# A change to a kernel

A Trainium2 kernel in Tile for eight cores. Each change is traced through the code before it is run; then its result is given, and at the end why.

## The inputs

From the reference program:

~~~python
D_MODEL = 1024
BATCH = 1
SEQ = 1024
DEPTH = 1
NSA_HEADS = 8
NSA_KV_GROUPS = 2
NSA_HEAD_DIM = 64
NSA_REP = NSA_HEADS // NSA_KV_GROUPS
NSA_BRANCHES = 3
CMP_STRIDE = 16
CMP_BLOCK = 2 * CMP_STRIDE
CMP_HIDDEN = 2 * NSA_HEAD_DIM
SLC_BLOCK = 64
SLC_TOPK = 8
WINDOW = 512
Q_BLOCK = 128
RET_HEADS = 4
RET_HEAD_DIM = 128
RET_CHUNK = 128
N_BRANCH = 2
BRANCH_WIDTH = NSA_HEADS * NSA_HEAD_DIM
D_FF = -(-8 * D_MODEL // (3 * 256)) * 256
EPS = 1e-6
NEG_INF = -1e9
FORCE_BONUS = 1e4
Q_W = NSA_HEADS * NSA_HEAD_DIM
KV_W = NSA_BRANCHES * 2 * NSA_KV_GROUPS * NSA_HEAD_DIM
NSA_GATE_W = NSA_HEADS * NSA_BRANCHES
RET_W = 4 * RET_HEADS * RET_HEAD_DIM
MERGE_W = N_BRANCH * D_MODEL
N_IN = Q_W + KV_W + NSA_GATE_W + RET_W + MERGE_W
kernel_name = 'hybrid_nsa_retention_block'
_drawn_inputs = setup_float32
def setup_float32(seed: int = 0) -> dict:
    key = jax.random.key(0)
    ks = jax.random.split(key, 16)
    f32 = jnp.float32
    def nrm(k, shape, scale):
        return jax.random.normal(k, shape, f32) * scale
    def gain(k, shape):
        return 1.0 + 0.01 * jax.random.normal(k, shape, f32)
    L, dh = DEPTH, NSA_HEAD_DIM
    return {
        'x': jax.random.normal(ks[0], (BATCH, SEQ, D_MODEL), f32),
        'norm1_g': gain(ks[1], (L, D_MODEL)),
        'w_in': nrm(ks[2], (L, D_MODEL, N_IN), D_MODEL ** -0.5),
        'nsa_q_norm': gain(ks[3], (L, dh)),
        'nsa_k_norm': gain(ks[4], (L, NSA_BRANCHES, dh)),
        'cmp_pe': nrm(ks[5], (L, 2, CMP_BLOCK, dh), 0.1),
        'cmp_w1': nrm(ks[6], (L, 2, CMP_BLOCK, dh, CMP_HIDDEN), (CMP_BLOCK * dh) ** -0.5),
        'cmp_w2': nrm(ks[7], (L, 2, CMP_HIDDEN, dh), CMP_HIDDEN ** -0.5),
        'ret_gn_g': gain(ks[8], (L, RET_HEADS, RET_HEAD_DIM)),
        'w_branch': nrm(ks[9], (L, N_BRANCH, BRANCH_WIDTH, D_MODEL), BRANCH_WIDTH ** -0.5),
        'w_out': nrm(ks[10], (L, D_MODEL, D_MODEL), D_MODEL ** -0.5),
        'norm2_g': gain(ks[11], (L, D_MODEL)),
        'ffn_w_gate': nrm(ks[12], (L, D_MODEL, D_FF), D_MODEL ** -0.5),
        'ffn_w_up': nrm(ks[13], (L, D_MODEL, D_FF), D_MODEL ** -0.5),
        'ffn_w_down': nrm(ks[14], (L, D_FF, D_MODEL), D_FF ** -0.5),
    }
def setup_float32(seed=0):
    import zlib
    import numpy as np
    out = dict(_drawn_inputs(seed))
    spreads = {}
    factors = {'norm1_g': 6.837,
     'nsa_q_norm': 8.0,
     'nsa_k_norm': 8.0,
     'cmp_pe': 3.299,
     'ret_gn_g': 8.0,
     'norm2_g': 8.0}
    for name, (base, spread) in spreads.items():
        noise = np.random.default_rng([zlib.crc32(name.encode()), seed]).standard_normal(out[name].shape)
        drawn = base * np.exp(spread * noise) if base else spread * noise
        out[name] = jnp.asarray(drawn.astype(out[name].dtype))
    for name, factor in factors.items():
        out[name] = (out[name] * factor).astype(out[name].dtype)
    return out
def setup_inputs():
    return {k: jnp.asarray(v).astype(jnp.bfloat16) for k, v in setup_float32(0).items()}
~~~

## The kernel

This version passes the check below. Parts that the changes do not touch are left out, as marked.

~~~python
import numpy as np
import ml_dtypes
import concourse.bass as bass
from concourse import mybir
BF = mybir.dt.bfloat16
F32 = mybir.dt.float32
AF = mybir.ActivationFunctionType
OP = mybir.AluOpType
AX = mybir.AxisListType
NEG = -1e9
EPS = 1e-6
def input_shard_spec():
    return {"x": (None, ("core_a", "core_b", "hbm"), None)}
def _tables():
# ... lines 15 to 18 left out
    for pid in range(8):
        g, j, r = pid // 4, pid % 4, pid // 2
        gam = 1.0 - 2.0 ** (-5.0 - r)
        F = [np.stack([np.full(128, gam ** 128.0), (h2 == 0) * 1.0, (h2 == 1) * 1.0], 1)]
# ... lines 23 to 47 left out
        A = np.zeros((128, 4, 2, 32))
# ... lines 49 to 67 left out
def kernel(tc, ins, outs):
    from contextlib import ExitStack
    nc = tc.nc
    V, S, G, T = nc.vector, nc.scalar, nc.gpsimd, nc.tensor
# ... lines 72 to 86 left out
    with es:
        cst = es.enter_context(tc.sbuf_pool(name="cst", bufs=1, side="left"))
        per = es.enter_context(tc.sbuf_pool(name="per", bufs=1, side="right", reuse_waits="tile"))
        ps = es.enter_context(tc.psum_pool(name="ps", bufs=1))
        S.preload_act_table_set("natural_log_exp_and_others")
        ld = nc.sync.dma_start
        stream = []
        Sync = mybir.DependencyInfo(mybir.DependencyClass.Sync, mybir.DependencyReason.DATA)
        gate = []
        def sdma(out, in_):
            ins_ = ld(out=out, in_=in_)
            if gate:
                tc.add_manual_dep(ins_.ins, gate.pop().ins.name, Sync, reason="send first")
            if len(stream) >= 3:
                tc.add_manual_dep(ins_.ins, stream[-3].ins.name, Sync, reason="pace")
            stream.append(ins_)
# ... lines 103 to 106 left out
        rings = [(per, "w8", 9)]
        def w8(shape):
            p_, tag, n = rings[-1]
            return p_.tile(shape, BF, name=tag, tag=tag, bufs=n)
        def bank(tag="S"):
            return ps.tile([128, 512], F32, name=tag, tag=tag, bufs=2)
        def bankb(tag="tr"):
            return ps.tile([128, 1024], BF, name=tag, tag=tag, bufs=1)
        def bank1(tag="acc"):
            return ps.tile([128, 512], F32, name=tag, tag=tag, bufs=1)
        rab = cst.tile([128, 8, 32], F32, name="rab")
        rq = cst.tile([128, 8, 256], BF, name="rq")
        KT = [cst.tile([96, 1024], BF, name=f"KT{b}") for b in range(2)]
        vaug = cst.tile([128, 8, 194], BF, name="vaug")
# ... lines 121 to 125 left out
        cc = es2.enter_context(tc.collective(replica_groups=groups, shared_outs=[rab[:], rq[:], KTr[0], KTr[1], vaug[:], rret[:], rr[:], ry[:]], sems=7))
        a2a = "R p S f -> S p R f"
# ... lines 128 to 130 left out
        at_ = attp.__enter__()
        early = tc.sbuf_pool(name="early", bufs=1, side="right")
        ep = early.__enter__()
        g1B = ep.tile([128, 1024], BF, name="g1B")
        sdma(g1B[:], ins["norm1_g"][0].partition_broadcast(128))
        cbp = cst.tile([128, NP], BF, name="cbp")
        ld(out=cbp[:], in_=cpd[:, :])
        def wcols(c0, n):
            t_ = w8([128, 8, n])
            if n > 256:
                wdma(t_[:], win[:, :, c0:c0 + n])
# ... lines 142 to 147 stand in the diff
        ld(out=gq[:, 0:1], in_=ins["nsa_q_norm"][0].rearrange("(d o) -> d o", o=1))
# ... lines 149 to 161 stand in the diff
            ld(out=KT[b][64:96, :], in_=kad[:, 0:1024])
        ld(out=KC[64:96, :], in_=kad[:, 1024:1088])
        ld(out=QT[1][64:96].rearrange("p a b c d -> p (a b c d)"), in_=qad[ds(pid, 1), :, :].rearrange("o p c -> p (o c)"))
        cb = at_.tile([128, NB], BF, name="cb")
        sdma(cb[:], cbd[ds(pid, 1), :, :].rearrange("o p c -> p (o c)"))
        w2 = at_.tile([128, 2, 64], BF, name="w2")
        ld(out=w2[:], in_=ins["cmp_w2"][0].rearrange("v f d -> f v d"))
        kdec = cst.tile([128, 4], F32, name="kdec")
        ld(out=kdec[:], in_=kdd[:, :])
        cf = at_.tile([128, NF], F32, name="cf")
        ld(out=cf[:], in_=cfd[ds(pid, 1), :, :].rearrange("o p c -> p (o c)"))
        gn = cst.tile([128, 4], BF, name="gn")
        ld(out=gn[:], in_=ins["ret_gn_g"][0].rearrange("r e -> e r"))
# ... lines 175 to 181 left out
        Ainit = cb[:, 1148:1212]
        rowok = cf[:, 195:199]
        fold = cf[:, 199:327]
        ident = cbp[:, 0:128]
# ... lines 186 to 192 left out
        vmt = ep.tile([128, 8, 194], BF, name="vm")
        vm = vmt[:, :, 0:130].rearrange("p s (b d) -> p s b d", b=2)
# ... lines 195 to 197 left out
        def rs_(t_):
            S.activation(t_, t_, AF.Ln, bias=eps[0:t_.shape[0], :])
            S.activation(t_, t_, AF.Exp, scale=-0.5)
# ... lines 201 to 205 left out
        hT = cst.tile([128, 8, 128], BF, name="hT")
# ... lines 207 to 214 left out
        def rowproj(w, n, tag="Z"):
            pt = bank(tag)
            for k in range(8):
                T.matmul(pt[:, 0:n], lhsT=hT[:, k], rhs=w[:, k, 0:n], start=(k == 0), stop=(k == 7))
            return pt
        def colproj(pt, w, c):
            for k in range(8):
                T.matmul(pt[:, c * 128:(c + 1) * 128], lhsT=w[:, k, c * 128:(c + 1) * 128], rhs=hT[:, k], start=(k == 0), stop=(k == 7))
        kg = cst.tile([64, 3], F32, name="kg")
# ... lines 224 to 229 stand in the diff
        qsm = ep.tile([128, 8], F32, name="qsm")
        qh = ep.tile([128, 8, 64], BF, name="qh")
        S.activation(qsq[:], pqv, AF.Square, scale=0.125)
        V.tensor_reduce(qsm[:], qsq[:], AX.X, OP.add)
        rs_(qsm[:])
        pkvb = rowproj(wkv, 512)
        for n in range(2):
            V.tensor_tensor(qh[:, n * 4:n * 4 + 4], pqv[:, n * 4:n * 4 + 4], qsm[:, n * 4:n * 4 + 4].unsqueeze(2).to_broadcast([128, 4, 64]), OP.mult)
        pkv = pkvb[:].rearrange("p (b v g d) -> p b v g d", b=2, v=2, g=2)
# ... lines 239 to 247 stand in the diff
                for h2 in range(2):
                    c = hp * 2 + h2
                    T.transpose(tqs[gg][0:64, c * 128:(c + 1) * 128], qh[:, gg * 4 + h2 * 2 + hp, :], ident)
        qmv = qm[:].rearrange("p (g a b) (h i) -> p g a b h i", g=2, a=2, h=4)
        for jl in range(2):
            for gg in (1, 0):
                src = tqs[gg][0:64, 0:512].rearrange("p (h b i) -> p h b i", h=4, b=2)
# ... lines 255 to 271 stand in the diff
                src = tks[b][0:64, gg * 128:(gg + 1) * 128].unsqueeze(1).to_broadcast([64, 4, 128])
                if b:
                    S.activation(km[:, b, gg * 4:(gg + 1) * 4, :], src, AF.Copy, scale=kg[:, b + 1:b + 2])
                else:
                    V.tensor_scalar(km[:, b, gg * 4:(gg + 1) * 4, :], src, kg[:, b + 1:b + 2], None, OP.mult)
        nk = 0
# ... lines 278 to 324 stand in the diff
            wdma(t_[:], ins["w_branch"][0, n].rearrange("(k p) d -> p k d", p=128))
            wbr.insert(0, t_)
        wo = []
        for n in range(2):
            t_ = w8([128, 4, 1024])
# ... lines 330 to 336 stand in the diff
            return 4 if b < 5 else 2
        fgu = []
        def load_gu(n):
            b, i = n // 2, n % 2
            W = len_(b) * 128
# ... lines 342 to 355 stand in the diff
                        S.copy(rmv[:, :, hf, 0, :], src)
# ... lines 357 to 381 stand in the diff
            S.activation(ze[:], zc[:], AF.Exp, scale=-1.0)
            S.activation(ze[:], ze[:], AF.Ln, bias=one[:])
            if n == 0:
                S.activation(ze[:], ze[:], AF.Exp, scale=-1.0)
                G.tensor_tensor(ze[:], zc[:], ze[:], OP.mult)
                G.tensor_tensor(sgr[:], ze[:].rearrange("p (r c) -> p r c", r=4), gn[:].unsqueeze(2).to_broadcast([128, 4, 128]), OP.mult)
            else:
                S.activation(gz[:, (n - 1) * 4:n * 4].rearrange("p a b -> p (a b)"), ze[:], AF.Exp, scale=-1.0)
        A = at_.tile([128, 2, 4, 2, 32], BF, name="A")
        gt = at_.tile([128, 4, 2, 3], F32, name="gt")
        gtv = gt[:].rearrange("p s a b -> p s (a b)")
        rqv = rq[:].rearrange("p (s b) f -> p s b f", b=2)[:, :, ds((pid // 2) % 2, 1), :]
        def qt_copy(b):
            V.tensor_copy(QT[b][0:64].rearrange("p s a b i -> p s (a b i)"), rqv[0:64].rearrange("p s o f -> p s (o f)"))
        for b in (1, 0):
            V.tensor_copy(A[:, b].rearrange("p s h c -> p s (h c)"), Ainit.unsqueeze(1).to_broadcast([128, 4, 64]))
        gav = vaug[:].rearrange("p (s b) f -> p s b f", b=2)[:, :, ds((pid // 2) % 2, 1), :]
# ... lines 399 to 404 stand in the diff
            sgv = tg[:, 0:48].rearrange("p (s h c) -> p s h c", s=4, h=2)
            V.tensor_scalar(gtv, sgv[:, :, 0, :], hm0, None, OP.mult)
            V.scalar_tensor_tensor(gtv, sgv[:, :, 1, :], hm1, gtv, OP.mult, OP.add)
        ovb = cbp[0:63, 128:144]
        ya = at_.tile([128, 4, 2, 64], F32, name="ya")
        VC = at_.tile([64, 64], BF, name="VC")
        cm = at_.tile([128, 8], F32, name="cm")
        ce = at_.tile([128, 504], F32, name="ce")
# ... lines 413 to 419 stand in the diff
            hid = at_.tile([128, 2, 63], F32, name="hid")
            hv = hid0[:].rearrange("p (v a) n -> p v a n", a=2)
            V.tensor_tensor(hid[:], hv[:, :, 0, 0:63], hv[:, :, 1, 1:64], OP.add)
            ge = at_.tile([128, 2, 63], F32, name="ge")
            V.tensor_tensor(ge[:], hid[:], hid[:], OP.mult)
            V.tensor_scalar(ge[:], ge[:], 0.044715, 1.0, OP.mult, OP.add)
            V.tensor_tensor(ge[:], ge[:], hid[:], OP.mult)
            V.tensor_scalar(ge[:], ge[:], -2.0 * 0.7978845608028654, 43.0, OP.mult, OP.min)
            cs_["hid"], cs_["ge"] = hid, ge
        def cmp1b():
            ge = cs_["ge"]
            S.activation(ge[:], ge[:], AF.Exp)
            S.activation(ge[:], ge[:], AF.Ln, bias=one[:])
            S.activation(ge[:], ge[:], AF.Exp, scale=-1.0)
        def cmp1c():
            hg = at_.tile([128, 2, 63], BF, name="hg")
            V.tensor_tensor(hg[:], cs_["hid"][:], cs_["ge"][:], OP.mult)
            pc = bank1()
            for kv in range(2):
                T.matmul(pc[0:63, kv * 64:(kv + 1) * 64], lhsT=hg[:, kv, :], rhs=w2[:, kv, :], start=True, stop=True)
            cs_["pc"] = pc
        def cmp2a():
            pc = cs_["pc"]
            kcs = at_.tile([64, 1], F32, name="kcs")
            kcj = at_.tile([64, 64], F32, name="kcj")
            S.activation(kcj[0:63, :], pc[0:63, 0:64], AF.Square, scale=0.125, accum_out=kcs[0:63, :])
            rs_(kcs[0:63, :])
            kch = at_.tile([64, 64], BF, name="kch")
            V.tensor_scalar(kch[0:63, :], pc[0:63, 0:64], kcs[0:63, :], None, OP.mult)
            V.tensor_copy(VC[0:63, :], pc[0:63, 64:128])
            cs_["kch"] = kch
        def cmp3():
            tkc = bankb()
            T.transpose(tkc[0:64, 0:63], cs_["kch"][0:63, :], ident[0:63, 0:63])
            V.tensor_scalar(KC[0:64, 0:63], tkc[0:64, 0:63], kg[:, 0:1], None, OP.mult)
        def cmp4a():
            pS = bank("T")
            for s in range(4):
                for hp in range(2):
                    c = (s * 2 + hp) * 63
                    T.matmul(pS[:, c:c + 63], lhsT=QT[1][0:66, s, hp], rhs=KC[0:66, 0:63], start=True, stop=False)
                    T.matmul(pS[:, c:c + 63], lhsT=ident, rhs=cmask[:, s], start=False, stop=True)
            pSv = pS[:, 0:504].rearrange("p (a n) -> p a n", a=8)
            V.tensor_reduce(cm[:], pSv, AX.X, OP.max)
            V.tensor_tensor(cev, pSv, cm[:].unsqueeze(2).to_broadcast([128, 8, 63]), OP.subtract)
        def cmp4b():
            S.activation(ce[:], ce[:], AF.Exp)
        def cmp4c():
            V.tensor_reduce(cm[:], cev, AX.X, OP.add)
            V.reciprocal(cm[:], cm[:])
            V.tensor_tensor(cm[:].rearrange("p (s h) -> p s h", s=4), cm[:].rearrange("p (s h) -> p s h", s=4), rowok.unsqueeze(2).to_broadcast([128, 4, 2]), OP.mult)
            cp = at_.tile([128, 8, 64], BF, name="cp")
            V.tensor_tensor(cp[:, :, 0:63], cev, cm[:].unsqueeze(2).to_broadcast([128, 8, 63]), OP.mult)
            cs_["cp"] = cp
        def cmp5():
            tPs = [bankb(), bank("Z")[:].bitcast(BF)]
            for n in range(2):
                for a in range(4):
                    T.transpose(tPs[n][0:63, a * 128:(a + 1) * 128], cs_["cp"][:, n * 4 + a, 0:63], ident)
            for n in range(2):
                (S.copy if n else V.tensor_copy)(PTc[0:63, 2 * n:2 * n + 2].rearrange("p a b c d -> p (a b c d)"), tPs[n][0:63, 0:512])
        def cmp6a():
            pI = bank("Z")
            for s in range(4):
                for hp in range(2):
                    T.matmul(pI[:, s * 16:(s + 1) * 16], lhsT=PTc[0:63, s, hp], rhs=ovb, start=(hp == 0), stop=(hp == 1))
# ... lines 486 to 492 stand in the diff
            irep = at_.tile([128, 4, 16], F32, name="irep")
            for s in range(4):
                V.max(out=t8[:, s], in_=imp[:, s])
            for s in range(4):
                V.match_replace(out=irep[:, s], in_to_replace=t8[:, s], in_values=imp[:, s], imm_value=-3e38)
            V.tensor_tensor(imp[:], imp[:], irep[:], OP.is_equal)
            V.tensor_scalar(A[:, 0, :, :, 3:19], imp[:].unsqueeze(2).to_broadcast([128, 4, 2, 16]), NEG, None, OP.mult)
# ... lines 500 to 508 left out
        def aug_write(b, s0, s1):
            tA = bankb()
            for s in range(s0, s1):
                for hp in range(2):
                    c = (s * 2 + hp) * 128
                    T.transpose(tA[64:96, c:c + 128], A[:, b, s, hp, :], ident)
            S.copy(QT[b][64:96, s0:s1].rearrange("p a b c d -> p (a b c d)"), tA[64:96, s0 * 256:s1 * 256])
        yT = cst.tile([128, 8, 128], BF, name="yT")
        pm = at_.tile([128, 2, 4, 2, 4], F32, name="pm")
        def kgroups(b, s):
            return list(range(0, s + 1)) if b == 0 else list(range(max(0, s - 2), s + 1))
        def mask_of(b, s, kq):
            return 0 if kq == s else (1 if (b == 1 and kq == s - 2) else None)
        def max_group(b, s, m):
            kq = kgroups(b, s)[m]
            K = 83 if b == 0 else 67
            pt = bank("S")
            mk = mask_of(b, s, kq)
            for hp in range(2):
                T.matmul(pt[:, hp * 256:(hp + 1) * 256], lhsT=QT[b][0:K, s, hp], rhs=KT[b][0:K, kq * 256:(kq + 1) * 256], start=True, stop=(mk is None))
                if mk is not None:
                    T.matmul(pt[:, hp * 256:(hp + 1) * 256], lhsT=ident, rhs=mrow[mk], start=False, stop=True)
# ... lines 531 to 537 stand in the diff
            K = 83 if b == 0 else 67
            if m == 0:
                PTs[b, s] = at_.tile([128, 4, 2, 256], BF, name="PT", tag="PT", bufs=3)
            pt = bank("T")
            mk = mask_of(b, s, kq)
            for kt in range(2):
                T.matmul(pt[:, kt * 256:(kt + 1) * 256], lhsT=KT[b][0:K, kq * 256 + kt * 128:kq * 256 + (kt + 1) * 128], rhs=QT[b][0:K, s], start=True, stop=(mk is None))
                if mk is not None:
                    T.matmul(pt[:, kt * 256:(kt + 1) * 256], lhsT=ident, rhs=mT[mk][:, kt, :].unsqueeze(1).to_broadcast([128, 4, 64]), start=False, stop=True)
            S.activation(PTs[b, s][:, m].rearrange("p a b -> p (a b)"), pt[:], AF.Exp)
        def att_pv(b, s):
# ... lines 549 to 551 left out
            for hp in range(2):
                for m, kq in enumerate(kgs):
                    for kt in range(2):
                        T.matmul(po[:, hp * 65:(hp + 1) * 65], lhsT=PT[:, m, kt, hp * 128:(hp + 1) * 128], rhs=vaug[:, kq * 2 + kt, b * 65:(b + 1) * 65],
                                 start=(m == 0 and kt == 0), stop=(m == len(kgs) - 1 and kt == 1))
            pov = po[:, 0:130].rearrange("p (h d) -> p h d", h=2)
            cd = at_.tile([128, 2], F32, name="cd", tag="cd", bufs=2)
            V.reciprocal(cd[:], pov[:, :, 64])
            V.tensor_tensor(cd[:], cd[:], gt[:, s, :, b + 1], OP.mult)
            if b == 1:
                V.tensor_tensor(ya[:, s], pov[:, :, 0:64], cd[:].unsqueeze(2).to_broadcast([128, 2, 64]), OP.mult)
# ... lines 563 to 580 stand in the diff
        st = at_.tile([128, 8, 128], F32, name="st")
        stb = at_.tile([128, 8, 128], BF, name="stb")
        qdT = at_.tile([128, 8, 128], BF, name="qdT")
        kr = at_.tile([128, 8, 128], BF, name="kr")
        def ret1():
            G.tensor_tensor(qdT[:], rv4[:, :, 0, :], qdB.unsqueeze(1).to_broadcast([128, 8, 128]), OP.mult)
            tk = bankb()
            for c in range(8):
                T.transpose(tk[:, c * 128:(c + 1) * 128], rv4[:, c, 1, :], ident)
            S.copy(kr[:].rearrange("p a b -> p (a b)"), tk[:])
        rst = []
        def ret2a():
            for n in range(2):
                pt = bank("Z")
                rst.append(pt)
                for c in range(n * 4, min(n * 4 + 4, 7)):
                    T.matmul(pt[:, (c % 4) * 128:(c % 4 + 1) * 128], lhsT=kr[:, c], rhs=rv4[:, c, 3, :], start=True, stop=True)
        def ret2b():
            for c in range(7):
                src = rst[c // 4][:, (c % 4) * 128:(c % 4 + 1) * 128]
                if c == 0:
                    V.tensor_copy(st[:, 1], src)
                else:
                    V.scalar_tensor_tensor(st[:, c + 1], st[:, c], gC, src, OP.mult, OP.add)
            G.tensor_copy(stb[:, 1:8], st[:, 1:8])
        ret_at = []
        def ret3(n):
            pt = bank("Z")
            for c in range(4):
                T.matmul(pt[:, c * 128:(c + 1) * 128], lhsT=rv4[:, n * 4 + c, 1, :], rhs=rv4[:, n * 4 + c, 0, :], start=True, stop=True)
            at = at_.tile([128, 4, 128], BF, name="at", tag="at", bufs=2)
            V.tensor_tensor(at[:], pt[:].rearrange("p (c i) -> p c i", c=4), DT.unsqueeze(1).to_broadcast([128, 4, 128]), OP.mult)
            ret_at.append(at)
        def ret4(n):
# ... lines 615 to 621 left out
            if n == 1:
                inc = cc.remote_dma_broadcast_einops(rr[:], oT[:], remote_sem=cc.sems[5], rearrange=a2a)
                cc.wait_inc(cc.sems[5], inc, acquire=[rr[:]])
        yr = cst.tile([128, 4, 128], BF, name="yr")
        yrf = yr[:].rearrange("p a b -> p (a b)")
        yc = cst.tile([128, 512], F32, name="yc")
        yR = cst.tile([128, 4, 128], BF, name="yR")
        def gn1():
            rv = rr[:].rearrange("p (r h) f -> p r h f", h=2)
            V.tensor_tensor(yr[:], rv[:, :, 0], rv[:, :, 1], OP.add)
# ... lines 632 to 640 stand in the diff
            S.activation(yrs[:], pv[:], AF.Ln, bias=eps[:])
            S.activation(yrs[:], yrs[:], AF.Exp, scale=-0.5)
            V.tensor_tensor(yc[:], yc[:], yrs[:], OP.mult)
            V.tensor_tensor(yR[:].rearrange("p a b -> p (a b)"), yc[:], sgr[:].rearrange("p a b -> p (a b)"), OP.mult)
        def free_early():
# ... lines 646 to 790 stand in the diff
            pt = bank("Z")
            for k in range(8):
                T.matmul(pt[:], lhsT=mx[:, k], rhs=wo[k // 4][:, k % 4, n * 512:(n + 1) * 512], start=(k == 0), stop=(k == 7))
            V.tensor_tensor(x2[:, n * 512:(n + 1) * 512], x_t[:, n * 512:(n + 1) * 512], pt[:], OP.add)
            junk = lp.tile([128, 512], BF, name="junk2", tag="junk2", bufs=1)
            S.activation(junk[:], x2[:, n * 512:(n + 1) * 512], AF.Square, scale=1.0 / 32, accum_out=x2s[:, n:n + 1])
        r2 = lp.tile([128, 1], F32, name="r2")
        V.tensor_tensor(r2[:], x2s[:, 0:1], x2s[:, 1:2], OP.add)
# ... lines 799 to 826 left out
        every = [per.tile([128, 8, 512], BF, name="w8", tag="w8", bufs=9) for n in range(2)]
        orr = outs[0][0].rearrange("(r p) d -> p r d", p=128)
        for n in range(2):
# ... lines 830 to 836 left out
            with tc.collective(replica_groups=groups, shared_outs=[every[n][:]], sems=1) as c2:
                (sem,) = c2.sems
                inc = c2.remote_dma_broadcast_einops(every[n][:], ot[:], remote_sem=sem, repeat="R p f -> S p R f")
                c2.wait_inc(sem, inc, acquire=[every[n][:]])
            for hf in range(2):
                nc.sync.dma_start(out=orr[:, hf * 4:(hf + 1) * 4, n * 512:(n + 1) * 512], in_=every[n][:, hf * 4:(hf + 1) * 4, :])
~~~

## The check

Each version is built for the chip and then run in the instruction-level simulator with its race detector on. The run must end, and the outputs must be finite and agree with the reference within bounds. A version can fail by a data race, a semaphore race, a deadlock, NaN or inf, wrong values, a read of memory that it has not written, or a refusal by the build. The simulator fills memory that was never written with NaN and refuses most reads of bytes that still belong to an earlier tile. Tile gives a tile its slot at its first write; tiles of one tag take their slots in the order in which the code first writes them, while other ready work may be reordered; a deadlock over slots is found when the kernel is built.

## Change 1, to the kernel above

~~~diff
--- before.py
+++ after.py
@@ -142,6 +142,13 @@
             else:
                 sdma(t_[:], win[:, :, c0:c0 + n])
             return t_
+        wc = wcols(512, 256)
+        pe = ep.tile([32, 2, 64], BF, name="pe")
+        ld(out=pe[:], in_=ins["cmp_pe"][0].rearrange("v l d -> l v d"))
+        w1 = w8([128, 32, 128])
+        for kv in range(2):
+            for lh in range(2):
+                sdma(w1[kv * 64:(kv + 1) * 64, lh * 16:(lh + 1) * 16], ins["cmp_w1"][0, kv].rearrange("l d f -> d l f")[:, lh * 16:(lh + 1) * 16])
         wq = wcols(0, 512)
         wkv = wcols(768, 512)
         gq = cst.tile([64, 4], BF, name="gq")
@@ -149,13 +156,6 @@
         ld(out=gq[:, 1:4], in_=ins["nsa_k_norm"][0].rearrange("b d -> d b"))
         wzg = ep.tile([128, 8, 24], BF, name="wzg")
         ld(out=wzg[:], in_=win[:, :, 1280:1304])
-        wc = wcols(512, 256)
-        pe = ep.tile([32, 2, 64], BF, name="pe")
-        ld(out=pe[:], in_=ins["cmp_pe"][0].rearrange("v l d -> l v d"))
-        w1 = w8([128, 32, 128])
-        for kv in range(2):
-            for lh in range(2):
-                sdma(w1[kv * 64:(kv + 1) * 64, lh * 16:(lh + 1) * 16], ins["cmp_w1"][0, kv].rearrange("l d f -> d l f")[:, lh * 16:(lh + 1) * 16])
         QT = [at_.tile([96, 4, 2, 2, 64], BF, name=f"QT{b}") for b in range(2)]
         KC = at_.tile([96, 64], BF, name="KC")
         for b in (1, 0):
@@ -224,6 +224,33 @@
         V.tensor_scalar(kg[:], gq[:, 1:4], 0.125, None, OP.mult)
         V.tensor_tensor(kg[:], kg[:], gq[:, 0:1].to_broadcast([64, 3]), OP.mult)
         wr = [wcols(1304, 512)]
+        cs_ = {}
+        pc_ = bank("Z")
+        for gg in range(2):
+            for kv in range(2):
+                for k in range(8):
+                    T.matmul(pc_[kv * 64:(kv + 1) * 64, gg * 128:(gg + 1) * 128], lhsT=wc[:, k, kv * 128 + gg * 64:kv * 128 + gg * 64 + 64], rhs=hT[:, k], start=(k == 0), stop=(k == 7))
+        tpe = bankb()
+        for kv in range(2):
+            T.transpose(tpe[kv * 64:(kv + 1) * 64, 0:32], pe[:, kv, :], ident[0:32, 0:32])
+        peT = ep.tile([128, 32], F32, name="peT")
+        V.tensor_copy(peT[:], tpe[:, 0:32])
+        kvp = ep.tile([128, 2, 16, 16], BF, name="kvp")
+        for part in range(2):
+            V.tensor_tensor(kvp[:, part], pc_[:, 0:256].rearrange("p (c l) -> p c l", l=16), peT[:, part * 16:(part + 1) * 16].unsqueeze(1).to_broadcast([128, 16, 16]), OP.add)
+        pts = [bank("T"), bank("T")]
+        for kv in range(2):
+            for part in range(2):
+                for l in range(16):
+                    c = part * 16
+                    T.matmul(pts[kv][:, c:c + 16], lhsT=w1[kv * 64:(kv + 1) * 64, part * 16 + l, :], rhs=kvp[kv * 64:(kv + 1) * 64, part, :, l], start=(l == 0), stop=(l == 15))
+        hab = ep.tile([128, 8, 4, 8], F32, name="hab")
+        for kv in range(2):
+            pv_ = pts[kv][:, 0:32].rearrange("p (a g c) -> p a g c", a=2, g=2)
+            for gg in range(2):
+                S.copy(hab[:, gg * 4:(gg + 1) * 4, kv * 2:kv * 2 + 2], pv_[:, :, gg, :].unsqueeze(1).to_broadcast([128, 4, 2, 8]))
+        n1 = cc.remote_dma_broadcast_einops(rab[:], hab[:].rearrange("p s a c -> p s (a c)"), remote_sem=cc.sems[3], rearrange=a2a)
+        cc.wait_inc(cc.sems[3], n1, acquire=[rab[:]])
         pq = rowproj(wq, 512)
         qsq = ep.tile([128, 8, 64], F32, name="qsq")
         pqv = pq[:].rearrange("p (h d) -> p h d", d=64)
@@ -239,9 +266,6 @@
         kh = ep.tile([128, 2, 2, 64], BF, name="kh")
         ksq = ep.tile([128, 2, 2, 64], F32, name="ksq")
         ksm = ep.tile([128, 2, 2], F32, name="ksm")
-        S.activation(ksq[:], pkv[:, :, 0], AF.Square, scale=0.125)
-        V.tensor_reduce(ksm[:], ksq[:], AX.X, OP.add)
-        rs_(ksm[:])
         tqs = [bank(t_)[:].bitcast(BF) for t_ in ("S", "S")]
         for gg in range(2):
             for hp in range(2):
@@ -255,17 +279,15 @@
                 (V.tensor_copy if gg else S.copy)(qmv[0:64, gg, :, jl], src[:, :, jl, :].unsqueeze(1).to_broadcast([64, 2, 4, 64]))
         n2 = cc.remote_dma_broadcast_einops(rq[0:64], qm[0:64], remote_sem=cc.sems[0], rearrange=a2a)
         cc.wait_inc(cc.sems[0], n2, acquire=[rq[0:64]])
-        pc_ = bank("Z")
-        for gg in range(2):
-            for kv in range(2):
-                for k in range(8):
-                    T.matmul(pc_[kv * 64:(kv + 1) * 64, gg * 128:(gg + 1) * 128], lhsT=wc[:, k, kv * 128 + gg * 64:kv * 128 + gg * 64 + 64], rhs=hT[:, k], start=(k == 0), stop=(k == 7))
+        S.activation(ksq[:], pkv[:, :, 0], AF.Square, scale=0.125)
+        V.tensor_reduce(ksm[:], ksq[:], AX.X, OP.add)
+        rs_(ksm[:])
         V.tensor_tensor(kh[:], pkv[:, :, 0], ksm[:].unsqueeze(3).to_broadcast([128, 2, 2, 64]), OP.mult)
         tks = [bank("T")[:].bitcast(BF) for b in range(2)]
+        pzg = rowproj(wzg, 24, "S")
         for gg in range(2):
             for b in (1, 0):
                 T.transpose(tks[b][0:64, gg * 128:(gg + 1) * 128], kh[:, b, gg, :], ident)
-        pzg = rowproj(wzg, 24, "S")
         km = ep.tile([64, 2, 8, 128], BF, name="km")
         for gg in range(2):
             for b in (1, 0):
@@ -278,47 +300,29 @@
         for b in (1, 0):
             nk += cc.remote_dma_broadcast_einops(KTr[b], km[:, b], remote_sem=cc.sems[1], rearrange=a2a)
         cc.wait_inc(cc.sems[1], nk, acquire=[KTr[0], KTr[1]])
-        sg = ep.tile([128, 24], F32, name="sg")
-        V.tensor_scalar(sg[:], pzg[:, 0:24], -1.0, 80.0, OP.mult, OP.min)
-        S.activation(sg[:], sg[:], AF.Exp)
-        tpe = bankb()
-        for kv in range(2):
-            T.transpose(tpe[kv * 64:(kv + 1) * 64, 0:32], pe[:, kv, :], ident[0:32, 0:32])
-        peT = ep.tile([128, 32], F32, name="peT")
-        V.tensor_copy(peT[:], tpe[:, 0:32])
-        V.tensor_scalar(sg[:], sg[:], 1.0, None, OP.add)
-        sgb = ep.tile([128, 24], BF, name="sgb")
-        with nc.allow_low_precision("gates"):
-            V.reciprocal(sgb[:], sg[:])
-        tg = bankb()
-        for gg in range(2):
-            T.transpose(tg[64:76, gg * 128:(gg + 1) * 128], sgb[:, gg * 12:(gg + 1) * 12], ident)
-        kvp = ep.tile([128, 2, 16, 16], BF, name="kvp")
-        for part in range(2):
-            V.tensor_tensor(kvp[:, part], pc_[:, 0:256].rearrange("p (c l) -> p c l", l=16), peT[:, part * 16:(part + 1) * 16].unsqueeze(1).to_broadcast([128, 16, 16]), OP.add)
-        for gg in range(2):
-            S.copy(vm[:, gg * 4:(gg + 1) * 4, :, 0:64], pkv[:, :, 1, gg, :].unsqueeze(1).to_broadcast([128, 4, 2, 64]))
-        vmv = vmt[:].rearrange("p (g a b) f -> p g a b f", g=2, a=2)
-        for gg in range(2):
-            V.tensor_copy(vmv[64:76, gg, :, :, 130:194], tg[64:76, gg * 128:gg * 128 + 128].rearrange("p (b i) -> p b i", b=2).unsqueeze(1).to_broadcast([12, 2, 2, 64]))
-        nv = cc.remote_dma_broadcast_einops(vaug[:], vmt[:], remote_sem=cc.sems[2], rearrange=a2a)
-        cc.wait_inc(cc.sems[2], nv, acquire=[vaug[:]])
-        pts = [bank("T"), bank("S")]
-        for kv in range(2):
-            for part in range(2):
-                for l in range(16):
-                    c = part * 16
-                    T.matmul(pts[kv][:, c:c + 16], lhsT=w1[kv * 64:(kv + 1) * 64, part * 16 + l, :], rhs=kvp[kv * 64:(kv + 1) * 64, part, :, l], start=(l == 0), stop=(l == 15))
-        hab = ep.tile([128, 8, 4, 8], F32, name="hab")
-        for kv in range(2):
-            pv_ = pts[kv][:, 0:32].rearrange("p (a g c) -> p a g c", a=2, g=2)
+        def vsend_a():
+            sg = ep.tile([128, 24], F32, name="sg")
+            V.tensor_scalar(sg[:], pzg[:, 0:24], -1.0, 80.0, OP.mult, OP.min)
+            S.activation(sg[:], sg[:], AF.Exp)
+            cs_["sg"] = sg
             for gg in range(2):
-                S.copy(hab[:, gg * 4:(gg + 1) * 4, kv * 2:kv * 2 + 2], pv_[:, :, gg, :].unsqueeze(1).to_broadcast([128, 4, 2, 8]))
-        n1 = cc.remote_dma_broadcast_einops(rab[:], hab[:].rearrange("p s a c -> p s (a c)"), remote_sem=cc.sems[3], rearrange=a2a)
-        cc.wait_inc(cc.sems[3], n1, acquire=[rab[:]])
-        gate.append(cc.last_trigger)
+                S.copy(vm[:, gg * 4:(gg + 1) * 4, :, 0:64], pkv[:, :, 1, gg, :].unsqueeze(1).to_broadcast([128, 4, 2, 64]))
+        def vsend_b():
+            sg = cs_["sg"]
+            V.tensor_scalar(sg[:], sg[:], 1.0, None, OP.add)
+            sgb = ep.tile([128, 24], BF, name="sgb")
+            with nc.allow_low_precision("gates"):
+                V.reciprocal(sgb[:], sg[:])
+            tg = bankb()
+            for gg in range(2):
+                T.transpose(tg[64:76, gg * 128:(gg + 1) * 128], sgb[:, gg * 12:(gg + 1) * 12], ident)
+            vmv = vmt[:].rearrange("p (g a b) f -> p g a b f", g=2, a=2)
+            for gg in range(2):
+                V.tensor_copy(vmv[64:76, gg, :, :, 130:194], tg[64:76, gg * 128:gg * 128 + 128].rearrange("p (b i) -> p b i", b=2).unsqueeze(1).to_broadcast([12, 2, 2, 64]))
+            nv = cc.remote_dma_broadcast_einops(vaug[:], vmt[:], remote_sem=cc.sems[2], rearrange=a2a)
+            cc.wait_inc(cc.sems[2], nv, acquire=[vaug[:]])
         wr += [wcols(1304 + n * 512, 512) for n in (1, 2)]
-        zw = [wcols(2840 + n * 512, 512) for n in range(5)]
+        zw = {n: wcols(2840 + n * 512, 512) for n in (0, 3, 4, 1, 2)}
         wbr = []
         for n in (1, 0):
             t_ = w8([128, 4, 1024])
@@ -330,7 +334,7 @@
             wdma(t_[:], ins["w_out"][0].rearrange("(k p) d -> p k d", p=128)[:, n * 4:(n + 1) * 4, :])
             wo.append(t_)
         g2B = cst.tile([128, 1024], BF, name="g2B")
-        ld(out=g2B[:], in_=ins["norm2_g"][0].partition_broadcast(128))
+        sdma(g2B[:], ins["norm2_g"][0].partition_broadcast(128))
         ffd = [ins["ffn_w_gate"][0].rearrange("(k p) n -> p k n", p=128), ins["ffn_w_up"][0].rearrange("(k p) n -> p k n", p=128),
                ins["ffn_w_down"][0].rearrange("(k p) n -> p k n", p=128)]
         def len_(b):
@@ -342,14 +346,16 @@
             t_ = w8([128, 8, 512])
             wdma(t_[:, :, 0:W], ffd[i][:, :, b * 512:b * 512 + W])
             fgu.append(t_)
-        for n in range(6):
-            load_gu(n)
         rmv = rm[:].rearrange("p (r h) a c -> p r h a c", h=2)
-        def ret_proj(n):
+        rps = {}
+        def ret_q(n, c):
+            if c == 0:
+                rps[n] = bank("Z")
+            pt = rps[n]
             if n < 2:
-                pt = bank("Z")
-                for c in range(4):
-                    colproj(pt, wr[n], c)
+                colproj(pt, wr[n], c)
+                if c < 3:
+                    return
                 src = pt[:].rearrange("p (r c) -> p r c", r=4)
                 for hf in range(2):
                     if n == 0:
@@ -357,25 +363,31 @@
                     else:
                         S.mul(rmv[:, :, hf, 1, :], src, 128.0 ** -0.5)
             else:
-                pt = rowproj(wr[2], 512)
+                for k in (2 * c, 2 * c + 1):
+                    T.matmul(pt[:], lhsT=hT[:, k], rhs=wr[2][:, k, :], start=(k == 0), stop=(k == 7))
+                if c < 3:
+                    return
                 src = pt[:].rearrange("p (r h c) -> p r h c", r=4, h=2)
                 for hf in range(2):
-                    cs_ = slice(hf * 64, (hf + 1) * 64)
-                    S.copy(rmv[:, :, hf, 2, cs_], src[:, :, hf, :])
+                    sl = slice(hf * 64, (hf + 1) * 64)
+                    S.copy(rmv[:, :, hf, 2, sl], src[:, :, hf, :])
                 for hf in range(2):
-                    cs_ = slice(hf * 64, (hf + 1) * 64)
-                    V.tensor_tensor(rmv[:, :, hf, 3, cs_], src[:, :, hf, :], kdec[:].unsqueeze(2).to_broadcast([128, 4, 64]), OP.mult)
+                    sl = slice(hf * 64, (hf + 1) * 64)
+                    V.tensor_tensor(rmv[:, :, hf, 3, sl], src[:, :, hf, :], kdec[:].unsqueeze(2).to_broadcast([128, 4, 64]), OP.mult)
                 inc = cc.remote_dma_broadcast_einops(rret[:], rm[:].rearrange("p s a c -> p s (a c)"), remote_sem=cc.sems[4], rearrange=a2a)
                 cc.wait_inc(cc.sems[4], inc, acquire=[rret[:]])
+                free_early()
         gz = cst.tile([128, 16, 128], BF, name="gz")
         sgr = cst.tile([128, 4, 128], F32, name="sgr")
         zcs = {}
-        def zm_a(n):
-            pt = bank("Z")
-            for c in range(4):
-                colproj(pt, zw[n], c)
-            zcs[n] = zc = at_.tile([128, 512], F32, name="zc", tag="zc", bufs=2)
-            V.tensor_scalar(zc[:], pt[:], -43.0, None, OP.max)
+        def zm_q(n, c):
+            if c == 0:
+                zcs["p", n] = bank("Z")
+            pt = zcs["p", n]
+            colproj(pt, zw[n], c)
+            if c == 3:
+                zcs[n] = zc = at_.tile([128, 512], F32, name="zc", tag="zc", bufs=2)
+                V.tensor_scalar(zc[:], pt[:], -43.0, None, OP.max)
         def zm_b(n):
             zc = zcs[n]
             ze = at_.tile([128, 512], F32, name="ze", tag="ze", bufs=1)
@@ -399,6 +411,9 @@
         def gates():
             sgD = at_.tile([128, 4, 2, 64], BF, name="sgD")
             V.tensor_copy(sgD[64:76], gav[64:76, :, :, 130:194].to_broadcast([12, 4, 2, 64]))
+            cs_["sgD"] = sgD
+        def gates_b():
+            sgD = cs_["sgD"]
             tg = bankb()
             for s in range(4):
                 T.transpose(tg[:, s * 12:(s + 1) * 12], sgD[64:76, s].rearrange("p a i -> p (a i)"), ident[64:76, 64:76])
@@ -413,7 +428,6 @@
         cev = ce[:].rearrange("p (a n) -> p a n", a=8)
         PTc = at_.tile([64, 4, 2, 2, 64], BF, name="PTc")
         imp = at_.tile([128, 4, 16], F32, name="imp")
-        cs_ = {}
         def cmp1a():
             hid0 = at_.tile([128, 4, 64], F32, name="hid0")
             V.tensor_copy(hid0[:].rearrange("p a (r c) -> p a r c", r=8), rab[:].rearrange("p r (a c) -> p a r c", a=4))
@@ -486,7 +500,9 @@
             i1 = at_.tile([128, 64], F32, name="i1")
             V.tensor_copy(i1[:], pI[:, 0:64])
             cs_["pI"] = pI
-            T.matmul(pI[:, 64:128], lhsT=fold, rhs=i1[:], start=True, stop=True)
+            cs_["i1"] = i1
+        def cmp6c():
+            T.matmul(cs_["pI"][:, 64:128], lhsT=fold, rhs=cs_["i1"][:], start=True, stop=True)
         def cmp6b():
             V.tensor_tensor(imp[:], cs_["pI"][:, 64:128].rearrange("p (s j) -> p s j", s=4), bonus, OP.add)
             t8 = at_.tile([128, 4, 8], F32, name="t8")
@@ -531,7 +547,6 @@
             V.tensor_reduce(pm[:, b, s, :, m], pt[:].rearrange("p (h k) -> p h k", h=2), AX.X, OP.max)
         def att_aug(b, s):
             V.tensor_reduce(A[:, b, s, :, 2], pm[:, b, s, :, 0:len(kgroups(b, s))], AX.X, OP.max, negate=True)
-            aug_write(b, s, s + 1)
         PTs = {}
         def exp_group(b, s, m):
             kq = kgroups(b, s)[m]
@@ -563,18 +578,13 @@
             else:
                 for hp in range(2):
                     V.scalar_tensor_tensor(ya[:, s, hp], pov[:, hp, 0:64], cd[:, hp:hp + 1], ya[:, s, hp], OP.mult, OP.add)
-        def zipped(a, b):
-            na, nb = (len(kgroups(*a)) if a else 0), (len(kgroups(*b)) if b else 0)
-            for m in range(max(na, nb)):
-                if m < na:
-                    max_group(*a, m)
-                if m < nb:
-                    exp_group(*b, m)
-        def att_fin(s):
-            yb = at_.tile([128, 128], BF, name="yb", tag="yb", bufs=2)
-            V.tensor_copy(yb[:], ya[:, s].rearrange("p h d -> p (h d)"))
+        ybs = {}
+        def att_fin1(s):
+            ybs[s] = at_.tile([128, 128], BF, name="yb", tag="yb", bufs=2)
+            V.tensor_copy(ybs[s][:], ya[:, s].rearrange("p h d -> p (h d)"))
+        def att_fin2(s):
             ty = bankb()
-            T.transpose(ty[:, 0:128], yb[:], ident)
+            T.transpose(ty[:, 0:128], ybs[s][:], ident)
             V.tensor_copy(yT[:, 2 * s:2 * s + 2, :], ty[:, 0:128].unsqueeze(1).to_broadcast([128, 2, 128]))
         rv4 = rret[:].rearrange("p r (a c) -> p r a c", a=4)
         oT = cst.tile([128, 8, 128], BF, name="oT")
@@ -632,9 +642,10 @@
             pmu = bank("Z")
             T.matmul(pmu[:], lhsT=oned[:], rhs=yrf, start=True, stop=True)
             V.tensor_tensor(yc[:], yrf, pmu[:], OP.subtract)
-        def gn2():
-            ysq = at_.tile([128, 512], BF, name="ysq")
+        ysq = cst.tile([128, 512], BF, name="ysq")
+        def gn2a():
             S.activation(ysq[:], yc[:], AF.Square)
+        def gn2b():
             pv = bank("Z")
             T.matmul(pv[:], lhsT=oned[:], rhs=ysq[:], start=True, stop=True)
             yrs = at_.tile([128, 512], F32, name="yrs")
@@ -646,145 +657,214 @@
             early.__exit__(None, None, None)
             er = es.enter_context(tc.sbuf_pool(name="er", bufs=1, side="right", reuse_waits="tile"))
             rings.append((er, "w8b", 3))
-            for n in range(6, 9):
+            for n in range(3):
                 load_gu(n)
+            rings.pop()
+            for n in range(3, 8):
+                load_gu(n)
+        tbd = [yc[:], sgr[:].rearrange("p a b -> p (a b)")]
+        ups = {}
+        def u_q(br, n, c, out, mul=None):
+            if c == 0:
+                ups[br, n] = bank("S" if br else "T")
+            u = ups[br, n]
+            dc = n * 4 + c
+            for k in range(4):
+                rhs = yNv[0][:, k // 2, :, k % 2, :] if br == 0 else yR[:, k]
+                T.matmul(u[:, c * 128:(c + 1) * 128], lhsT=wbr[br][:, k, dc * 128:(dc + 1) * 128], rhs=rhs, start=(k == 0), stop=(k == 3))
+            if c == 3:
+                V.tensor_tensor(out, u[:], gz[:, br * 8 + n * 4:br * 8 + n * 4 + 4].rearrange("p a b -> p (a b)"), OP.mult)
+        yNv = []
+        fill = []
+        def add(fn, *a):
+            fill.append((fn, a))
+        for n in range(3):
+            for c4 in range(4):
+                add(ret_q, n, c4)
+        def zmf(n, prev):
+            for c4 in range(4):
+                if c4 == 1 and prev is not None:
+                    add(lambda n_, c_, p_: (zm_q(n_, c_), zm_b(p_)), n, c4, prev)
+                else:
+                    add(zm_q, n, c4)
+        zmf(0, None)
+        zmf(3, 0)
+        add(ret1)
+        add(lambda: (ret2a(), zm_b(3)))
+        add(lambda: (ret2b(), zm_q(4, 0)))
+        add(zm_q, 4, 1)
+        add(zm_q, 4, 2)
+        add(zm_q, 4, 3)
+        add(ret3, 0)
+        add(ret3, 1)
+        add(lambda: (zm_q(1, 0), zm_b(4)))
+        add(ret4, 0)
+        add(ret4, 1)
+        for c4 in range(1, 4):
+            add(zm_q, 1, c4)
+        add(zm_q, 2, 0)
+        add(lambda: (zm_q(2, 1), zm_b(1)))
+        add(gn1)
+        add(zm_q, 2, 2)
+        add(lambda: (gn2a(), zm_q(2, 3)))
+        add(gn2b)
+        add(zm_b, 2)
+        def f(n=1):
+            for _ in range(n):
+                if fill:
+                    fn, a = fill.pop(0)
+                    fn(*a)
         w, c = 1, 0
-        M, E, P, Au, F = max_group, exp_group, att_pv, att_aug, att_fin
-        V.tensor_copy(A[:, 1].rearrange("p s h c -> p s (h c)"), Ainit.unsqueeze(1).to_broadcast([128, 4, 64]))
+        M, E, P, A1, F1, F2 = max_group, exp_group, att_pv, att_aug, att_fin1, att_fin2
+        def A2(b, s):
+            aug_write(b, s, s + 1)
+        f(2)
+        cmp1a()
+        vsend_a()
+        f(2)
+        vsend_b()
+        cmp1b()
+        cmp1c()
         qt_copy(1)
         M(w, 0, 0)
+        cmp2a()
         M(w, 1, 0)
+        cmp3()
         M(w, 1, 1)
-        Au(w, 0)
+        cmp4a()
+        A1(w, 0)
+        A2(w, 0)
         gates()
+        f(2)
+        gates_b()
         M(w, 2, 0)
-        cmp1a()
-        cmp1b()
+        cmp4b()
         E(w, 0, 0)
+        qt_copy(0)
+        f(1)
+        cmp4c()
+        A1(w, 1)
         M(w, 2, 1)
-        Au(w, 1)
-        cmp1c()
+        A2(w, 1)
+        f(1)
+        cmp5()
+        E(w, 1, 0)
+        cmp6a()
         M(w, 2, 2)
-        cmp2a()
-        E(w, 1, 0)
+        cmp6c()
         E(w, 1, 1)
-        cmp3()
-        Au(w, 2)
+        cmp6b()
         P(w, 0)
-        cmp4a()
-        ret_proj(0)
+        f(1)
+        aug_write(0, 3, 4)
+        A1(w, 2)
+        f(1)
+        A2(w, 2)
+        M(c, 3, 0)
+        E(w, 2, 0)
+        aug_write(0, 0, 3)
+        M(c, 3, 1)
+        E(w, 2, 1)
+        M(c, 3, 2)
+        E(w, 2, 2)
+        M(c, 3, 3)
+        P(w, 1)
+        f(1)
+        A1(c, 3)
         M(w, 3, 0)
-        cmp4b()
-        E(w, 2, 0)
-        qt_copy(0)
-        V.tensor_copy(A[:, 0].rearrange("p s h c -> p s (h c)"), Ainit.unsqueeze(1).to_broadcast([128, 4, 64]))
-        cmp4c()
-        E(w, 2, 1)
+        A2(c, 3)
+        f(1)
         M(w, 3, 1)
-        E(w, 2, 2)
-        cmp5()
+        E(c, 3, 0)
+        f(1)
         M(w, 3, 2)
-        ret_proj(1)
-        cmp6a()
-        Au(w, 3)
-        P(w, 1)
-        cmp6b()
+        E(c, 3, 1)
+        P(w, 2)
+        f(1)
+        A1(w, 3)
+        E(c, 3, 2)
+        A2(w, 3)
+        M(c, 2, 0)
+        E(c, 3, 3)
+        f(1)
+        M(c, 2, 1)
         E(w, 3, 0)
+        f(1)
+        M(c, 2, 2)
         E(w, 3, 1)
-        ret_proj(2)
-        free_early()
-        P(w, 2)
-        aug_write(0, 3, 4)
+        f(1)
+        A1(c, 2)
         E(w, 3, 2)
-        for m in range(4):
-            M(c, 3, m)
-        zm_a(0)
+        A2(c, 2)
+        f(1)
+        M(c, 1, 0)
         P(w, 3)
         cmp7()
-        aug_write(0, 0, 3)
-        Au(c, 3)
-        zm_b(0)
-        for m in range(3):
-            M(c, 2, m)
-            E(c, 3, m)
-        zm_a(1)
-        E(c, 3, 3)
-        Au(c, 2)
-        zm_b(1)
-        ret1()
-        P(c, 3)
-        M(c, 1, 0)
         E(c, 2, 0)
+        f(1)
         M(c, 1, 1)
         E(c, 2, 1)
-        ret2a()
+        f(1)
+        P(c, 3)
+        A1(c, 1)
+        F1(3)
         E(c, 2, 2)
-        Au(c, 1)
-        ret2b()
+        A2(c, 1)
+        f(1)
         M(c, 0, 0)
-        ret3(0)
+        F2(3)
         E(c, 1, 0)
+        f(1)
         P(c, 2)
+        A1(c, 0)
+        F1(2)
         E(c, 1, 1)
-        ret3(1)
-        Au(c, 0)
-        F(3)
-        ret4(0)
+        A2(c, 0)
+        f(1)
+        F2(2)
+        f(1)
+        P(c, 1)
         E(c, 0, 0)
-        ret4(1)
-        P(c, 1)
-        F(2)
-        zm_a(2)
+        F1(1)
+        f(1)
+        F2(1)
         P(c, 0)
-        F(1)
-        F(0)
+        F1(0)
+        f(1)
+        F2(0)
         inc = cc.remote_dma_broadcast_einops(ry[:], yT[:], remote_sem=cc.sems[6], rearrange=a2a)
         cc.wait_inc(cc.sems[6], inc, acquire=[ry[:]])
-        zm_b(2)
-        zm_a(3)
-        gn1()
-        zm_a(4)
-        zm_b(3)
-        gn2()
-        zm_b(4)
+        while fill:
+            f()
+        for n in range(2):
+            for c4 in range(4):
+                u_q(1, n, c4, tbd[n])
+        load_gu(8)
+        load_gu(9)
         attp.__exit__(None, None, None)
         lp = es.enter_context(tc.sbuf_pool(name="late", bufs=1, side="left", reuse_waits="tile"))
-        rings.append((lp, "w8c", 4))
         fdn = []
         def load_dn(b):
             t_ = w8([128, 4, 1024]) if b < 5 else lp.tile([128, 2, 1024], BF, name="fd5")
             wdma(t_[:, 0:len_(b)], ffd[2][:, b * 4:b * 4 + len_(b), :])
             fdn.append(t_)
-        for b in range(2):
+        load_gu(10)
+        load_gu(11)
+        rings.append((lp, "w8c", 4))
+        for b in range(4):
             load_dn(b)
-        rings.append(rings[0])
-        for n in range(6 + 3, 12):
-            load_gu(n)
         rings.pop()
-        load_dn(2)
-        load_dn(3)
-        rings.append(rings[0])
         load_dn(4)
-        rings.pop()
         load_dn(5)
         mx = lp.tile([128, 8, 128], BF, name="mx")
-        def branch(br, n):
-            u = bank("S" if br else "T")
-            for c in range(4):
-                dc = n * 4 + c
-                for k in range(4):
-                    rhs = yNv[:, k // 2, :, k % 2, :] if br == 0 else yR[:, k]
-                    T.matmul(u[:, c * 128:(c + 1) * 128], lhsT=wbr[br][:, k, dc * 128:(dc + 1) * 128], rhs=rhs, start=(k == 0), stop=(k == 3))
-            o = lp.tile([128, 512], F32, name="tb", tag="tb", bufs=3)
-            V.tensor_tensor(o[:], u[:], gz[:, br * 8 + n * 4:br * 8 + n * 4 + 4].rearrange("p a b -> p (a b)"), OP.mult)
-            return o
-        tb = [branch(1, n) for n in range(2)]
         yN1 = lp.tile([128, 2, 256], BF, name="yN1")
         V.tensor_copy(yN1[:], ry[:].rearrange("p (g a b) f -> p g a (b f)", g=2, a=2)[:, :, ds(pid % 2, 1), :].rearrange("p g o f -> p g (o f)"))
-        yNv = yN1[:].rearrange("p g (s h i) -> p g s h i", s=2, h=2)
+        yNv.append(yN1[:].rearrange("p g (s h i) -> p g s h i", s=2, h=2))
         for n in range(2):
-            ta = branch(0, n)
-            V.tensor_tensor(mx[:, n * 4:n * 4 + 4].rearrange("p a b -> p (a b)"), ta[:], tb[n][:], OP.add)
+            ta = lp.tile([128, 512], F32, name="ta", tag="ta", bufs=2)
+            for c4 in range(4):
+                u_q(0, n, c4, ta[:])
+            V.tensor_tensor(mx[:, n * 4:n * 4 + 4].rearrange("p a b -> p (a b)"), ta[:], tbd[n], OP.add)
         x2 = lp.tile([128, 1024], F32, name="x2")
         x2s = lp.tile([128, 2], F32, name="x2s")
         for n in range(2):
~~~

### Trace

1. Hunks in order.
 - The `wc`, `pe` and `w1` loads move ahead of `wq` and `wkv` (tag `w8`).
 - The compressed-branch projection, `kvp`, `hab` and the `rab` send (`cc.sems[3]`) move ahead of `pq`. `pts` becomes T,T and `cs_` is created here.
 - The `ksq` work moves after the `rq` send, and `pzg` moves before the `tks` transposes.
 - The `vaug` send becomes `vsend_a` and `vsend_b`, and `gate.append` goes.
 - `zw` becomes a dict in load order 0,3,4,1,2. `g2B` goes through `sdma`.
 - The first six `load_gu` calls move into `free_early`.
 - `ret_proj` and `zm_a` split into quarters `ret_q` and `zm_q`, which hold a Z bank across calls.
 - `gates`, `cmp6a`, `att_aug`, `att_fin` and `gn2` split. `ysq` goes to `cst`.
 - A `fill` list and a new schedule replace the old one. The late re-initialisations of `A` go. `branch` becomes `u_q`, writing `yc`, `sgr` and `ta`.

2. Ring `w8`, 9 slots. First writes: wc s0, w1 s1, wq s2, wkv s3, wr0 s4, wr1 s5, wr2 s6, zw0 s7, zw3 s8. Then zw4 s0, zw1 s1, zw2 s2, wbr1 s3, wbr0 s4, wo0 s5, wo1 s6. In `free_early`, gu0..2 take `w8b`, and `rings.pop()` returns to `w8`: gu3 s7, gu4 s8, gu5 s0, gu6 s1, gu7 s2, gu8 s3, gu9 s4, gu10 s5, gu11 s6. Does any load wait for a reader that needs a later load of the tag? gu3 waits for `zm_q(0,*)`, and gu7 for `zm_q(2,*)`; both read loads already ahead in the order. gu8 waits for `u_q(1,*)`, written before it. gu9 waits for `u_q(0,*)`, which reads `wbr[0]`, `ry` and `gz`, none loaded after gu9. gu10 and gu11 wait for the `wo` matmuls, which read `mx` and `wo`. dn4 takes s7 behind gu3, a block-1 weight. No cycle shows. The body of `wdma` is left out.

3. `fgu` order: `free_early` appends 0,1,2, then 3..7; later come 8, 9, 10, 11. Indices stay in order. `rings` has only `per` when `load_gu(8..11)` run; `w8c` gives four slots to dn0..3.

4. Z, two banks. `pc_` is read by the two `kvp` adds and freed; `pq` and `pkvb` follow. `pkvb` stays live until `vsend_a` copies `pkv[:, :, 1, gg, :]`. Fills 0,1 are `ret_q(0,0)` and `ret_q(0,1)`, whose bank replaces `pq`, already consumed by `qh`. `vsend_a` then frees `pkvb`. Fills 2,3 finish `rps[0]`. Fills 4,5,6,7 are `ret_q(1,*)`, the last before `cmp5`. `cmp5` takes one Z and `cmp6a` the other; `cmp6b` frees `pI` before fill 8, `ret_q(2,0)`. No third live bank occurs.

5. Z in the later fills. 12-15 are `zm_q(0,*)`, 16-19 `zm_q(3,*)`, 20 `ret1`, 21 `ret2a` with two banks and none else live, since zm3 was evacuated at 19. Fill 22 runs `ret2b()` first, releasing both, then `zm_q(4,0)`. 26 and 27 are `ret3`, each evacuated by the `DT` multiply. At 28 `zm_q(1,0)` holds one bank across `ret4`, whose body is left out. `gn1` at 36 takes the second bank beside zm2 and evacuates into `yc`; `gn2b` at 39 comes after zm2 closes at 38. Two suffice in the printed lines.

6. Does splitting an accumulation break it? For `ret_q(2,c)`, k runs (0,1),(2,3),(4,5),(6,7) with `start=(k == 0)` on one whole bank, and no other matmul names that bank in between. The Trainium skill's PSUM page says a first matmul clears written bits over the bank and quadrants it writes; in `colproj` each 128-column group finishes k=7 before the next starts, so clearing bits there harms no open sum. `cmp6c` starts on columns 64:128 after the 0:64 groups closed and `i1` copied them; bits are cleared, not data.

7. S, T, tr. `tqs` S,S are evacuated into `qm` before `pzg` needs a slot; `pzg` lives until `sg` is computed in `vsend_a`, before the first `M`. `pts` T,T are freed by the `hab` copies before `tks` T,T. Each `bankb()` use is evacuated within its own function, `gates_b`, `att_fin2` and `aug_write` included.

8. `free_early` runs at fill 11. Counting calls: 2, 2, 2, then singles for 6, 7, 8, 9, 10, and 11 after `A2(c, 3)`. `vsend_a` and `vsend_b`, the last makers of `early` tiles, ran after fills 1 and 3. The `rm` send is written just before `free_early()`. No `ep` access is written later.

9. The `A` contents. Is the removal of the re-initialisation a loss? `for b in (1, 0): V.tensor_copy(A[:, b]...)` stays earlier and covers all 32 columns of both. `cmp6b` writes columns 3:19 of b=0 before `aug_write(0,3,4)` and `aug_write(0,0,3)`. `A1` writes only column 2. `qt_copy(0)` and `aug_write(0,3,4)` precede `M(c,3,0)`, so rows 0:83 of `QT[0]` are written for s=3.

10. Attention order, per (b,s). (1,0): M, A1, A2, E, P. (1,1): M twice, A1 after `cmp4c`, A2, E twice, P. (1,2): three M, A1, A2, three E, P. (1,3): three M, A1, A2, three E, P. (0,3): four M, A1, A2, four E, P after `cmp7`. (0,2), (0,1), (0,0) likewise. `PT` has 3 slots with first writes w0,w1,w2,c3,w3,c2,c1,c0; w2 comes after P(w,0), w3 after P(w,2), c2 after P(w,3), c1 after P(c,3). At most two or three are live. `gates_b` fills `gt` before `P(w,0)`.

11. Output rows: `F1(3)` follows P(w,3), `cmp7` and P(c,3); `F2(0)` precedes the `ry` send. `yb` has two slots with one in use at a time. The body of `cmp7` is left out; it still comes after all `P(w,*)` and before all `P(c,*)`.

12. `zc` (2 slots): zc0 is consumed at fill 17, zc3 is made at 19 and consumed at 21, zc4 at 25 and 28, zc1 at 33 and 35, zc2 at 38 and 40. `zm_b(0)` writes `sgr` long before `gn2b` reads it.

13. `tbd` overwrites `yc` and `sgr`. Is either still needed? Their last reads are in `gn2b`, producing `yR`; `u_q(1,*)` reads `yR` and `gz[8:16]` from `zm_b(3)` and `zm_b(4)`. Tile orders the write after the reads. `yNv.append` precedes `u_q(0,*)`, so `yNv[0]` exists.

14. Names and sends. The local slice `cs_` became `sl`; `sg`, `sgD`, `i1` and `pI` are stored before use. Semaphores 0 to 6 keep one stream each. With `gate` empty only the manual `Sync` dependency of one load on a send goes; destinations `rab` and `vaug` keep their `wait_inc` with `acquire`. `ysq` shifts 1 KiB from `at_` to `cst`, and `ta` has one slot fewer than `tb`.

15. The riskiest new access is the Z bank held across foreign calls, above all `rps[0]` beside the live `pkvb`; `S.copy(vm..., pkv...)` in `vsend_a` closes it before the next Z tile. The gu9 load waiting on `wbr[0]` is next, and nothing it waits for needs a later load of the tag. The forecast is that the check is met, with the remaining doubt in the lines left out.

Verdict before the run: it passes the check (chance of passing: 80 in 100).

### Result

The version passed the check.

## Why change 1 passed

A near version deadlocked:

~~~text
concourse.bass_interp.DeadlockException: Deadlock detected!
Tile Z_1145 (needed by I-1146, InstMatmult from kernel.py::607) is waiting for a slot of tag 'Z' (without tag= or offset=, a tile's tag is its name) of pool 'ps' (bufs=2); all of that tag's slots are held by Z_1100, Z_1140.
Tile w8_820 (needed by I-821, InstDMACopy from kernel.py::97) is waiting for a slot of tag 'w8' (without tag= or offset=, a tile's tag is its name) of pool 'per' (bufs=9); all of that tag's slots are held by w8_409, w8_412, w8_415, w8_418, w8_421, w8_424, w8_427, w8_814, w8_817.
If the tiles on a line above must be live at the same time, raise bufs= for their tag or give some of them another tag.
[cut]
~~~

From that version to this one:

~~~diff
--- before.py
+++ after.py
@@ -691,7 +691,7 @@
         zmf(3, 0)
         add(ret1)
-        add(zm_q, 4, 0)
         add(lambda: (ret2a(), zm_b(3)))
-        add(lambda: (zm_q(4, 1), ret2b()))
+        add(lambda: (ret2b(), zm_q(4, 0)))
+        add(zm_q, 4, 1)
         add(zm_q, 4, 2)
         add(zm_q, 4, 3)
~~~

The tightest place is tag `Z` of pool `ps`, two banks, around `ret2a`. `ret2a` takes both banks itself: `for n in range(2): pt = bank("Z")`, and `ret2b` is their last reader. A quarter projection such as `zm_q` takes a bank at c == 0 and frees it only at c == 3.

In this version the fill before `ret1` ends with `zm_q(3, 3)`, whose `V.tensor_scalar(zc[:], pt[:], ...)` evacuates its bank. Then come `ret2a` with two banks and `(ret2b(), zm_q(4, 0))`: the release is written before the next request.

The near version had `add(zm_q, 4, 0)` before `ret2a`. That bank stays held until `zm_q(4, 3)`, four fills later. The second bank of `ret2a` is then a third, while the `zm_q` quarters that would free the first are written after it. The message says just this: `Z_1145` waits, the two slots are held by `Z_1100` and `Z_1140`. Line 607, which it names, is the matmul in `ret2a`, so `Z_1145` is the second bank of `ret2a`, `Z_1140` its first, and `Z_1100` the bank of `zm_q(4, 0)`. The `w8_820` line is likely a consequence, a load waiting for the slot of earlier weights whose reader is stuck behind.

The rule comes from the code and the message: tiles of one tag take slots in the order of their first writes, so on an engine whose order is fixed, as PE's is here by `tc.manual_schedule`, a held tile's release must not need work that lies behind a request that finds no slot.

On a chip. No chip run of this version is shown, and a pass in the simulator leaves that open.

The trace in hindsight. The forecast was right. Step 5 decided it: "two banks and none else live, since zm3 was evacuated at 19", and `ret2b()` first in fill 22. That is exactly where the near version failed.

The fill numbers 19 to 22, 28, 36 and 39 recount correctly against the `add` calls.

Step 15 names the bank held across foreign calls as riskiest but picks `rps[0]` beside `pkvb`; the near run points to `ret2a`, which step 5 had closed.

Step 2 rested on the unseen body of `wdma`, steps 5 and 11 on the left-out bodies of `ret4` and `cmp7`. The pass settles those doubts for the check.

To carry over. When projections are cut into quarters that hold a PSUM slot across queued calls, count the live tiles of that tag at each function that takes every slot at once, and check that, where an engine's order is fixed, each release is written before the next request that would find no slot.
